# A change to a kernel

A Trainium2 kernel in Tile for eight cores. Each change is traced through the code before it is run; then its result is given, and at the end why.

## The inputs

From the reference program:

~~~python
D_MODEL = 1024
BATCH = 1
SEQ = 1024
DEPTH = 1
CHUNK = 64
HEAD_DIM = 64
D_A = 384
HEADS_A = D_A // HEAD_DIM
D_B = 256
HEADS_B = D_B // HEAD_DIM
D_C = 384
HEADS_C = D_C // HEAD_DIM
D_MIX = D_A + D_B + D_C
IN_COLS = 2 * D_A + 3 * D_B + 2 * D_C
CONV_A_WIDTH = 31
CONV_B_WIDTH = 3
SG_BLOCK = 128
PEER_HEADS = 8
D_KEY = 256
N_KEYS = 128
N_EXPERTS = N_KEYS * N_KEYS
TOPK = 16
PEER_BLOCK = 128
PLE_DIM = 256
EPS = 1e-6
kernel_name = "hybrid_conv_sgmlp_peer_trunk"
_drawn_inputs = setup_float32
def setup_float32(seed: int = 0) -> dict:
    key = jax.random.key(0)
    ks = jax.random.split(key, 24)
    L, D = DEPTH, D_MODEL
    nrm = lambda k, shp, sc: jax.random.normal(k, shp, jnp.float32) * sc
    gain = lambda k, shp: 1.0 + 0.05 * jax.random.normal(k, shp, jnp.float32)
    return {
        "x": nrm(ks[0], (BATCH, SEQ, D), 1.0),
        "p": nrm(ks[1], (DEPTH, BATCH, SEQ, PLE_DIM), 1.0),
        "g_mix": gain(ks[2], (L, D)),
        "w_in": nrm(ks[3], (L, D, IN_COLS), D ** -0.5),
        "conv_a_w": nrm(ks[4], (L, CONV_A_WIDTH, D_A), CONV_A_WIDTH ** -0.5),
        "conv_a_b": nrm(ks[5], (L, D_A), 0.02),
        "ln_a_g": gain(ks[6], (L, D_A)),
        "ln_a_b": nrm(ks[7], (L, D_A), 0.02),
        "conv_b_w": nrm(ks[8], (L, CONV_B_WIDTH, D_B), CONV_B_WIDTH ** -0.5),
        "ln_c_g": gain(ks[9], (L, D_C)),
        "ln_c_b": nrm(ks[10], (L, D_C), 0.02),
        "w_s": nrm(ks[11], (L, HEADS_C, SG_BLOCK, SG_BLOCK), 0.5 * SG_BLOCK ** -0.5),
        "b_s": gain(ks[12], (L, HEADS_C, SG_BLOCK)),
        "w_out": nrm(ks[13], (L, D_MIX, D), D_MIX ** -0.5),
        "g_ffn": gain(ks[14], (L, D)),
        "w_q": nrm(ks[15], (L, D, PEER_HEADS * D_KEY), D ** -0.5),
        "sub_keys": nrm(ks[16], (L, PEER_HEADS, 2, N_KEYS, D_KEY // 2), (D_KEY // 2) ** -0.5),
        "expert_u": nrm(ks[17], (L, N_EXPERTS, D), D ** -0.5),
        "expert_v": nrm(ks[18], (L, N_EXPERTS, D), 0.1),
        "g_ple": gain(ks[19], (L, D)),
        "w_pe": nrm(ks[20], (L, PLE_DIM, D), PLE_DIM ** -0.5),
        "w_pg": nrm(ks[21], (L, D, D), D ** -0.5),
        "g_final": gain(ks[22], (D,)),
    }
def setup_float32(seed=0):
    import zlib
    import numpy as np
    out = dict(_drawn_inputs(seed))
    spreads = {}
    factors = {'conv_a_b': 4.803,
     'ln_a_g': 3.258,
     'ln_a_b': 8.0,
     'ln_c_g': 5.779,
     'ln_c_b': 23.134,
     'b_s': 2.678,
     'g_ffn': 6.657,
     'g_ple': 38.203}
    for name, (base, spread) in spreads.items():
        noise = np.random.default_rng([zlib.crc32(name.encode()), seed]).standard_normal(out[name].shape)
        drawn = base * np.exp(spread * noise) if base else spread * noise
        out[name] = __import__('jax').numpy.asarray(drawn.astype(out[name].dtype))
    for name, factor in factors.items():
        out[name] = (out[name] * factor).astype(out[name].dtype)
    return out
def setup_inputs():
    return {k: jnp.asarray(v).astype(jnp.bfloat16) for k, v in setup_float32(0).items()}
~~~

## The kernel

This version passes the check below.

~~~python
import concourse.bass as bass
from concourse import mybir
F32 = mybir.dt.float32
BF16 = mybir.dt.bfloat16
I32 = mybir.dt.int32
ACT = mybir.ActivationFunctionType
ALU = mybir.AluOpType
AX = mybir.AxisListType
EPS = 1e-6
ET = mybir.EngineType
GROUPS = [list(range(8))]
def input_shard_spec():
    ax = ("core_a", "core_b", "hbm")
    return {
        "p": (None, None, ax, None),
        "expert_u": (None, ax, None),
        "expert_v": (None, ax, None),
    }
SEGS = [(0, 1, 16), (1, 1, 8), (2, 1, 5), (3, 1, 4), (4, 1, 3), (5, 3, 2), (8, 8, 1)]
NCAND = sum(a * b for _, a, b in SEGS)
def kernel(tc, ins, outs):
    nc = tc.nc
    V, S, G, T, Y = nc.vector, nc.scalar, nc.gpsimd, nc.tensor, nc.sync
    out = outs[0]
    pid = Y.partition_id()
    vpid = V.partition_id()
    with (
        tc.sbuf_pool(name="big", bufs=1) as big,
        tc.sbuf_pool(name="cst", bufs=1) as cst,
        tc.sbuf_pool(name="wk", bufs=2) as wk,
        tc.psum_pool(name="pmm", bufs=4) as pmm,
        tc.psum_pool(name="ptp", bufs=2) as ptp,
        tc.psum_pool(name="pg", bufs=2) as pg,
        tc.manual_schedule(engines={ET.PE, ET.Activation, ET.DVE, ET.SP}),
    ):
        B_IN, B_OUT, B_TMP, B_U, B_V, B_N, B_G = 0, 36864, 53248, 69632, 102400, 135168, 151552
        off = {"t": B_TMP, "v": B_V}
        lim = {"t": B_TMP + 16384, "v": B_V + 32768}
        off["g"], lim["g"] = B_G, B_G + 16384
        def tmp(shape, dt_, name, where="t"):
            n = 4 if dt_ in (F32, I32) else 2
            for d in shape[1:]:
                n *= d
            n = (n + 31) // 32 * 32
            o = off[where]
            off[where] = o + n
            assert off[where] <= lim[where], name
            return big.tile(shape, dt_, name=name, offset=o)
        wr = tmp([8, 12, 4, 32], BF16, "wr", "v")
        V.memset(wr[:].rearrange("a g j c -> a (g j c)"), 0.0)
        mhalf = cst.tile([128, 8], F32, name="mhalf")
        V.memset(mhalf[:], -0.5)
        first = cst.tile([128, 1], BF16, name="first")
        S.activation(first[:], mhalf[:, 0:1], ACT.Square)
        ident = cst.tile([128, 128], BF16, name="ident")
        G.memset(ident[:], 1.0)
        G.affine_select(out=ident[:], in_=ident[:], compare_op=ALU.is_equal, fill=0.0, base=0,
                        pattern=[[-1, 128]], channel_multiplier=1)
        m8 = cst.tile([32, 8], F32, name="m8")
        V.memset(m8[:], 1.0)
        V.memset(m8[:, 0:1], 0.0)
        ones1 = cst.tile([1, 128], BF16, name="ones1")
        V.memset(ones1[:], 1.0)
        warm = cst.tile([128, 512], BF16, name="warm")
        V.memset(warm[:], 0.0)
        def keep_warm(num, n=512):
            pw = ptp.tile([128, n], F32, name="tp")
            for _ in range(num):
                T.matmul(pw[:], lhsT=warm[:, 0:128], rhs=warm[:, 0:n], start=True, stop=True)
        keep_warm(12)
        xm = cst.tile([128, 1024], BF16, name="xm")
        xh = tmp([32, 1024], BF16, "xh")
        Y.dma_start(out=xm[:], in_=ins["x"][0, bass.ds(pid * 128, 128), :])
        Y.dma_start(
            out=xh[:],
            in_=ins["x"][0].rearrange("(c r) d -> c r d", r=32)[bass.ds((pid * 4 + 31) % 32, 1)].rearrange(
                "o r d -> (o r) d"
            ),
        )
        rowsA = tmp([8, 128], BF16, "rowsA")
        rowsB = tmp([20, 128], BF16, "rowsB")
        rowsC = tmp([16, 128], BF16, "rowsC")
        S.dma_start(out=rowsA[:], in_=ins["g_mix"][0].rearrange("(c f) -> c f", f=128))
        w_in = big.tile([128, 8, 2304], BF16, name="w_in", offset=B_IN)
        wsrc = ins["w_in"][0].rearrange("(k p) c -> p k c", p=128)
        cab = tmp([1, 384], BF16, "cab")
        bsrow = tmp([6, 128], BF16, "bsrow")
        lng = tmp([128, 384], BF16, "lng")
        lnb = tmp([128, 384], BF16, "lnb")
        ws_n = tmp([128, 6, 128], BF16, "ws_n")
        Y.dma_start(out=w_in[:, :, 0:384], in_=wsrc[:, :, 0:384])
        for j in range(4):
            nk = 8 if j < 3 else 7
            Y.dma_start(out=wr[0:nk, :, j, :], in_=ins["conv_a_w"][0][j : 31 : 4].rearrange("k (g c) -> k g c", c=32))
        Y.dma_start(out=w_in[:, :, 384:768], in_=wsrc[:, :, 384:768])
        Y.dma_start(out=cab[:], in_=ins["conv_a_b"][0:1, :])
        Y.dma_start(out=w_in[:, :, 1920:2304], in_=wsrc[:, :, 1920:2304])
        Y.dma_start(out=rowsB[0:6], in_=ins["conv_b_w"][0].rearrange("k (c f) -> (k c) f", f=128))
        Y.dma_start(out=rowsB[6:9], in_=ins["ln_a_g"][0].rearrange("(c f) -> c f", f=128))
        Y.dma_start(out=rowsB[9:12], in_=ins["ln_a_b"][0].rearrange("(c f) -> c f", f=128))
        Y.dma_start(out=rowsB[12:20], in_=ins["g_ffn"][0].rearrange("(c f) -> c f", f=128))
        Y.dma_start(out=ws_n[:], in_=ins["w_s"][0].rearrange("h i j -> (h i) j").rearrange("(p q) j -> p q j", q=6))
        Y.dma_start(out=w_in[:, :, 1536:1920], in_=wsrc[:, :, 1536:1920])
        Y.dma_start(out=bsrow[:], in_=ins["b_s"][0])
        Y.dma_start(out=lng[:], in_=ins["ln_c_g"][0].partition_broadcast(128))
        Y.dma_start(out=lnb[:], in_=ins["ln_c_b"][0].partition_broadcast(128))
        Y.dma_start(out=w_in[:, :, 1024:1536], in_=wsrc[:, :, 1024:1536])
        Y.dma_start(out=rowsC[0:8], in_=ins["g_ple"][0].rearrange("(c f) -> c f", f=128))
        Y.dma_start(out=rowsC[8:16], in_=ins["g_final"].rearrange("(c f) -> c f", f=128))
        Y.dma_start(out=w_in[:, :, 768:1024], in_=wsrc[:, :, 768:1024])
        w_out = big.tile([128, 8, 1024], BF16, name="w_out", offset=B_OUT)
        wosrc = ins["w_out"][0].rearrange("(k p) c -> p k c", p=128)
        for k0, k1 in ((5, 8), (3, 5), (0, 3)):
            Y.dma_start(out=w_out[:, k0:k1], in_=wosrc[:, k0:k1])
        usrc = ins["expert_u"][0].rearrange("(a b) d -> b a d", b=128)
        uns = []
        for a2 in range(5):
            un = wk.tile([128, 2, 1024], BF16, name="un", tag="st", bufs=5)
            uns.append(un)
            Y.dma_start(out=un[:], in_=usrc[:, 2 * a2 : 2 * a2 + 2, :])
        def rstd_of(ss, scale, eps, nm):
            shape = list(ss.shape)
            l = wk.tile(shape, F32, name="lnt_" + nm, bufs=1)
            V.tensor_scalar(l[:], ss, scale, eps, ALU.mult, ALU.add)
            r = wk.tile(shape, F32, name="rst_" + nm, bufs=1)
            G.tensor_tensor(r[:], l[:], mhalf[0 : shape[0], 0 : shape[1]], ALU.pow)
            return r
        sq = tmp([128, 1024], BF16, "sq")
        sqh = tmp([32, 1024], BF16, "sqh")
        ssx = wk.tile([128, 2, 2], F32, name="ssx")
        V.memset(ssx[:], 1.0)
        lo_, hi_ = slice(0, 512), slice(512, 1024)
        S.activation(sq[:, lo_], xm[:, lo_], ACT.Square, accum_out=ssx[:, 0, 0:1])
        S.activation(sqh[:, lo_], xh[:, lo_], ACT.Square, accum_out=ssx[0:32, 1, 0:1])
        V.scalar_tensor_tensor(sq[:, hi_], xm[:, hi_], 1.0, xm[:, hi_], ALU.mult, ALU.mult, accum_out=ssx[:, 0, 1:2])
        V.scalar_tensor_tensor(sqh[:, hi_], xh[:, hi_], 1.0, xh[:, hi_], ALU.mult, ALU.mult, accum_out=ssx[0:32, 1, 1:2])
        ssm = wk.tile([128, 2], F32, name="ssm")
        V.tensor_tensor(ssm[:], ssx[:, :, 0], ssx[:, :, 1], ALU.add)
        rmh = rstd_of(ssm[:], 1.0 / 1024, EPS, "m")
        rm, rh = rmh[:, 0:1], rmh[0:32, 1:2]
        tpA = ptp.tile([128, 8], BF16, name="tp")
        T.transpose(tpA[:], rowsA[:], ident[0:8, 0:8])
        keep_warm(5)
        colsA = cst.tile([128, 8], F32, name="colsA")
        V.tensor_copy(colsA[:], tpA[:])
        dgm = tmp([128, 128], BF16, "dgm")
        V.tensor_scalar(dgm[:], ident[:], rm, None, ALU.mult)
        rh2 = wk.tile([32, 1], F32, name="rh2")
        V.tensor_tensor(rh2[:], rh, m8[:, bass.ds(vpid, 1)], ALU.mult)
        dgh = tmp([32, 32], BF16, "dgh")
        V.tensor_scalar(dgh[:], ident[0:32, 0:32], rh2[:], None, ALU.mult)
        idr = cst.tile([128, 32], BF16, name="idr")
        for j in range(4):
            G.tensor_copy(idr[32 * j : 32 * j + 32, :], ident[32 * j : 32 * j + 32, 32 * j : 32 * j + 32])
        w4 = cst.tile([128, 12, 8], BF16, name="w4")
        colsB = cst.tile([128, 36], F32, name="colsB")
        lnh = cst.tile([128, 6], F32, name="lnh")
        hb = tmp([128, 1024], BF16, "hb")
        aT = tmp([128, 8, 160], BF16, "aT")
        tms = [pmm.tile([128, 4, 128], F32, name="mm") for _ in range(2)]
        for kk in range(8):
            T.matmul(tms[kk // 4][:, kk % 4, :], lhsT=xm[:, kk * 128 : (kk + 1) * 128], rhs=dgm[:], start=True, stop=True)
        th_ = pmm.tile([128, 8, 32], F32, name="mm")
        for k in range(8):
            T.matmul(th_[:, k, :], lhsT=xh[:, k * 128 : (k + 1) * 128], rhs=dgh[:], start=True, stop=True)
        keep_warm(3)
        V.tensor_tensor(aT[:, 0:4, 32:160], tms[0][:], colsA[:, 0:4].unsqueeze(2).to_broadcast([128, 4, 128]), ALU.mult)
        for k in range(4):
            S.mul(aT[:, 4 + k, 32:160], tms[1][:, k, :], colsA[:, 4 + k : 5 + k])
        V.tensor_tensor(aT[:, :, 0:32], th_[:], colsA[:, 0:8].unsqueeze(2).to_broadcast([128, 8, 32]), ALU.mult)
        dga = tmp([128, 12, 8, 32], BF16, "dga", "v")
        dgb = tmp([128, 6, 128], BF16, "dgb", "v")
        y4 = tmp([128, 12, 156], BF16, "y4", "v")
        def zT(tiles, n0, pool=pmm):
            ps = pool.tile([128, len(tiles), 160 - n0], F32, name="mm" if pool is pmm else "pgm")
            for i, m in enumerate(tiles):
                for k in range(8):
                    T.matmul(ps[:, i, :], lhsT=w_in[:, k, m * 128 : (m + 1) * 128], rhs=aT[:, k, n0:160],
                             start=(k == 0), stop=(k == 7))
            return ps
        yT = tmp([128, 8, 128], BF16, "yT", "v")
        off_ioi = off["g"]
        sg = tmp([128, 3, 160], F32, "sg", "g")
        ya = tmp([128, 3, 161], BF16, "ya", "v")
        G.memset(ya[:, :, 160:161], 0.0)
        pval = pmm.tile([128, 3, 160], F32, name="mm")
        pgate = pmm.tile([128, 3, 160], F32, name="mm")
        for c in range(3):
            for k in range(8):
                T.matmul(pval[:, c, :], lhsT=w_in[:, k, c * 128 : (c + 1) * 128], rhs=aT[:, k, :], start=(k == 0), stop=(k == 7))
        tw4 = ptp.tile([128, 12, 8], BF16, name="tp")
        for g in range(12):
            T.transpose(tw4[:, g, :], wr[:, g].rearrange("a j c -> a (j c)"), ident[0:8, 0:8])
        V.tensor_scalar(w4[:], tw4[:], 0.5, None, ALU.mult)
        def mkdga(c):
            V.tensor_tensor(dga[:, 4 * c : 4 * c + 4], w4[:, 4 * c : 4 * c + 4].unsqueeze(3).to_broadcast([128, 4, 8, 32]),
                            idr[:].unsqueeze(1).unsqueeze(1).to_broadcast([128, 4, 8, 32]), ALU.mult)
        mkdga(0)
        mkdga(1)
        for c in range(3):
            for k in range(8):
                T.matmul(pgate[:, c, :], lhsT=w_in[:, k, (3 + c) * 128 : (4 + c) * 128], rhs=aT[:, k, :], start=(k == 0), stop=(k == 7))
        for c in range(3):
            S.activation(sg[:, c, :], pgate[:, c, :], ACT.Tanh, scale=0.5)
            V.scalar_tensor_tensor(ya[:, c, 0:160], sg[:, c, :], 1.0, pval[:, c, :], ALU.add, ALU.mult)
        for i in range(16):
            q, j = i // 4, i % 4
            e = (V, S, V, G, V, S, V, V, G, V, S, V, V, G, V, V)[i]
            dst = y4[32 * j : 32 * j + 32].rearrange("p (c q) t -> p q c t", q=4)[:, q]
            src = ya[32 * q : 32 * q + 32, :, j + 2 : j + 158]
            if e is S:
                S.copy(dst, src)
            else:
                e.tensor_copy(dst, src)
        mkdga(2)
        pv = pmm.tile([128, 384], F32, name="mm")
        for k in range(8):
            T.matmul(pv[:], lhsT=aT[:, k, 32:160], rhs=w_in[:, k, 1920:2304], start=(k == 0), stop=(k == 7))
        sel = cst.tile([6, 3, 128], BF16, name="sel")
        G.memset(sel[:], 1.0)
        for ci in range(3):
            for cond in (0, 1):
                G.affine_select(
                    out=sel[:, ci, :], in_=sel[:, ci, :], compare_op=ALU.is_ge, fill=0.0,
                    base=128 * ci if cond == 0 else 63 - 128 * ci,
                    pattern=[[1, 128]] if cond == 0 else [[-1, 128]],
                    channel_multiplier=-64 if cond == 0 else 64,
                )
        na = tmp([128, 384], BF16, "na", "v")
        vn = tmp([128, 384], BF16, "vn", "v")
        za = tmp([128, 3, 128], F32, "za", "g")
        tha = tmp([128, 3, 128], F32, "tha", "g")
        def gn_stats(pt, nm, nh, inv=True):
            st = wk.tile([128, nh, 6], F32, name="st" + nm, bufs=1)
            mv = wk.tile([128, nh, 2], F32, name="mv" + nm, bufs=1)
            for q in range(nh):
                V.bn_stats(st[:, q, :], pt[:, q * 64 : (q + 1) * 64])
            for q in range(nh):
                V.bn_aggr(mv[:, q, :], st[:, q, :])
            return mv, rstd_of(mv[:, :, 1], 1.0, EPS, nm) if inv else None
        def gn_apply(pt, dst, mv, r, nh):
            for q in range(nh):
                V.tensor_scalar(dst[:, q * 64 : (q + 1) * 64], pt[:, q * 64 : (q + 1) * 64],
                                mv[:, q, 0:1], r[:, q : q + 1], ALU.subtract, ALU.mult)
        def conv_a(c, pool):
            pc = pool.tile([128, 128], F32, name="pgm" if pool is pg else "mm")
            T.matmul(pc[:], lhsT=ones1[:], rhs=cab[:, c * 128 : (c + 1) * 128], start=True, stop=False, skip_group_check=True)
            for q in range(4):
                for k in range(8):
                    T.matmul(pc[:, 32 * q : 32 * q + 32], lhsT=y4[:, 4 * c + q, 4 * k : 4 * k + 128],
                             rhs=dga[:, 4 * c + q, k, :], start=False, stop=(k == 7), skip_group_check=True)
            return pc
        def branch_a_end(c):
            ta = ptp.tile([128, 128], BF16, name="tp")
            T.transpose(ta[:], na[:, c * 128 : (c + 1) * 128], ident[:])
            S.activation(tha[:, c, :], ta[:], ACT.Tanh, scale=lnh[:, c : c + 1], bias=lnh[:, 3 + c : 4 + c])
            V.tensor_scalar(za[:, c, :], ta[:], lnh[:, c : c + 1], lnh[:, 3 + c : 4 + c], ALU.mult, ALU.add)
            V.scalar_tensor_tensor(yT[:, c, :], tha[:, c, :], 1.0, za[:, c, :], ALU.add, ALU.mult)
        pu = zT((12, 13, 14), 32)
        pc0 = conv_a(0, pg)
        wsT = tmp([128, 6, 128], BF16, "wsT", "v")
        tw = ptp.tile([128, 6, 128], BF16, name="tp")
        for q in range(6):
            T.transpose(tw[:, q, :], ws_n[:, q, :], ident[:])
        tpB = ptp.tile([128, 20], BF16, name="tp")
        T.transpose(tpB[:], rowsB[:], ident[0:20, 0:20])
        uTs = wk.tile([128, 3, 128], BF16, name="uTs", bufs=1)
        S.copy(uTs[:], pu[:])
        mv0, r0_ = gn_stats(pc0[:], "a0", 2)
        mvv, _ = gn_stats(pv[:], "v", 6, False)
        rv = rstd_of(mvv[:, :, 1], 1.0, EPS, "v")
        nmv = wk.tile([128, 6], F32, name="nmv", bufs=1)
        G.tensor_tensor(nmv[:], mvv[:, :, 0], rv[:], ALU.mult)
        G.tensor_scalar(nmv[:], nmv[:], -1.0, None, ALU.mult)
        pc1 = conv_a(1, pg)
        S.copy(wsT[:].rearrange("j h i -> j (h i)").rearrange("j (p q) -> j q p", q=6), tw[:])
        mv1, r1_ = gn_stats(pc1[:], "a1", 2)
        pc2 = conv_a(2, pmm)
        gn_apply(pc0[:], na[:, 0:128], mv0, r0_, 2)
        V.tensor_copy(colsB[:, 0:20], tpB[:])
        for i in range(6):
            V.tensor_scalar(dgb[:, i, :], ident[:], colsB[:, i : i + 1], None, ALU.mult)
        mv2, r2_ = gn_stats(pc2[:], "a2", 2)
        V.memset(wsT[64:128, :, 0:64], 0.0)
        V.tensor_scalar(lnh[:], colsB[:, 6:12], 0.5, None, ALU.mult)
        gn_apply(pc1[:], na[:, 128:256], mv1, r1_, 2)
        pcg = zT((8, 9), 30)
        cg = tmp([128, 2, 130], F32, "cg", "g")
        S.copy(cg[:], pcg[:])
        for q in range(6):
            vs = slice(q * 64, (q + 1) * 64)
            S.activation(vn[:, vs], pv[:, vs], ACT.Identity, bias=nmv[:, q : q + 1], scale=rv[:, q : q + 1])
        pxb = zT((10, 11), 30, pg)
        yb = tmp([128, 2, 130], BF16, "yb", "v")
        V.tensor_tensor(yb[:], cg[:], pxb[:], ALU.mult)
        V.tensor_tensor(vn[:], vn[:], lng[:], ALU.mult)
        V.tensor_tensor(vn[:], vn[:], lnb[:], ALU.add)
        gn_apply(pc2[:], na[:, 256:384], mv2, r2_, 2)
        branch_a_end(0)
        pbg = zT((6, 7), 32)
        h = cst.tile([128, 1024], F32, name="h")
        ss2 = wk.tile([128, 2], F32, name="ss2", bufs=1)
        phs = [pmm.tile([128, 512], F32, name="mm") for _ in range(2)]
        def hmm(n, ks, first, last):
            for i, k in enumerate(ks):
                T.matmul(phs[n][:], lhsT=yT[:, k, :], rhs=w_out[:, k, n * 512 : (n + 1) * 512],
                         start=(first and i == 0), stop=(last and i == len(ks) - 1), skip_group_check=True)
        pcb = pg.tile([128, 2, 128], F32, name="pgm")
        for c in range(2):
            for k in range(3):
                T.matmul(pcb[:, c, :], lhsT=dgb[:, 2 * k + c, :], rhs=yb[:, c, k : 128 + k],
                         start=(k == 0), stop=(k == 2))
        for n in range(2):
            T.matmul(phs[n][:], lhsT=ident[:], rhs=xm[:, n * 512 : (n + 1) * 512], start=True, stop=False, skip_group_check=True)
        pmx = pg.tile([128, 3, 128], F32, name="pgm")
        for c in range(3):
            T.matmul(pmx[:, c, :], lhsT=sel[:, c, :], rhs=bsrow[:], start=True, stop=False, skip_group_check=True)
            for q in range(2):
                hd = 2 * c + q
                T.matmul(pmx[q * 64 : (q + 1) * 64, c, :], lhsT=vn[:, hd * 64 : (hd + 1) * 64], rhs=wsT[:, hd, :],
                         start=False, stop=True, skip_group_check=True)
        V.tensor_tensor(yT[:, 5:8, :], uTs[:], pmx[:], ALU.mult)
        branch_a_end(1)
        branch_a_end(2)
        bg = wk.tile([128, 2, 128], F32, name="bg", bufs=1)
        S.copy(bg[:], pbg[:])
        for n in range(2):
            hmm(n, (5, 6, 7), False, False)
        V.tensor_tensor(yT[:, 3:5, :], bg[:], pcb[:], ALU.mult)
        tpC = ptp.tile([128, 16], BF16, name="tp")
        T.transpose(tpC[:], rowsC[:], ident[0:16, 0:16])
        V.tensor_copy(colsB[:, 20:36], tpC[:])
        un = big.tile([128, 2, 1024], BF16, name="un5", offset=B_IN)
        uns.append(un)
        Y.dma_start(out=un[:], in_=usrc[:, 10:12, :])
        kn = big.tile([128, 16, 128], BF16, name="kn", offset=32768)
        Y.dma_start(out=kn[:], in_=ins["sub_keys"][0].rearrange("h s (kb j) d -> (h s kb) j d", j=16))
        uT = big.tile([128, 16, 8, 128], BF16, name="uT", offset=B_U)
        def u_transpose(n, pool):
            tu = pool.tile([128, 8, 128], BF16, name="tp" if pool is ptp else "mm" if pool is pmm else "pgm")
            for k in range(8):
                T.transpose(tu[:, k, :], uns[n // 2][:, n % 2, k * 128 : (k + 1) * 128], ident[:])
            def evict(e):
                if e is S:
                    S.copy(uT[:, n], tu[:])
                else:
                    V.tensor_copy(uT[:, n], tu[:])
            return evict
        for n in range(2):
            hmm(n, (3, 4), False, False)
        for n in range(2):
            hmm(n, (0, 1), False, False)
        for n in range(2):
            hmm(n, (2,), False, True)
        S.activation(sq[:, 0:512], phs[0][:], ACT.Square, accum_out=ss2[:, 0:1])
        V.tensor_copy(hb[:, 512:1024], phs[1][:])
        V.scalar_tensor_tensor(sq[:, 512:1024], hb[:, 512:1024], 1.0, hb[:, 512:1024], ALU.mult, ALU.mult, accum_out=ss2[:, 1:2])
        S.copy(hb[:, 0:512], phs[0][:])
        evs = [u_transpose(n, (pmm, pmm, ptp, ptp)[n]) for n in range(4)]
        ssf = wk.tile([128, 1], F32, name="ssf")
        V.tensor_tensor(ssf[:], ss2[:, 0:1], ss2[:, 1:2], ALU.add)
        rf = rstd_of(ssf[:], 1.0 / 1024, EPS, "f")
        evs[0](V)
        evs[1](S)
        evs[2](S)
        dgf = tmp([128, 128], BF16, "dgf")
        V.tensor_scalar(dgf[:], ident[:], rf[:], None, ALU.mult)
        evs[3](V)
        nfo = tmp([128, 8, 128], BF16, "nfo", "g")
        for pool, ks in ((pg, (0, 1, 2, 3)), (pg, (4, 5, 6)), (pmm, (7,))):
            tn = pool.tile([128, len(ks), 128], F32, name="pgm" if pool is pg else "mm")
            for i, kk in enumerate(ks):
                T.matmul(tn[:, i, :], lhsT=hb[:, kk * 128 : (kk + 1) * 128], rhs=dgf[:], start=True, stop=True)
            for i, kk in enumerate(ks):
                if len(ks) == 3:
                    S.mul(nfo[:, kk, :], tn[:, i, :], colsB[:, 12 + kk : 13 + kk])
                elif i == 0:
                    V.tensor_tensor(nfo[:, kk : kk + len(ks), :], tn[:],
                                    colsB[:, 12 + kk : 12 + kk + len(ks)].unsqueeze(2).to_broadcast([128, len(ks), 128]), ALU.mult)
        nfa = big.tile([128, 8, 8, 128], BF16, name="nfa", offset=B_N)
        with tc.collective(replica_groups=GROUPS, shared_outs=[nfa[:]], sems=1) as cc:
            inc = cc.remote_dma_broadcast_einops(nfa[:].rearrange("p r k t -> p r (k t)"), nfo[:].rearrange("p k t -> p (k t)"),
                                                 remote_sem=cc.sems[0], repeat="R p f -> S p R f")
            cc.wait_inc(cc.sems[0], inc, acquire=[nfa[:]])
        w_q = big.tile([128, 8, 2048], BF16, name="w_q", offset=B_V)
        G.tensor_copy(w_q[0:1, 0, 0:1], nfo[0:1, 7, 0:1])
        wqs = ins["w_q"][0].rearrange("(k p) c -> p k c", p=128)
        for q in range(4):
            Y.dma_start(out=w_q[:, :, q * 512 : (q + 1) * 512], in_=wqs[:, :, q * 512 : (q + 1) * 512])
            if 0 < q < 3:
                un = wk.tile([128, 2, 1024], BF16, name="un", tag="st", bufs=5)
                uns.append(un)
                Y.dma_start(out=un[:], in_=usrc[:, 10 + 2 * q : 12 + 2 * q, :])
        for n in range(2):
            sl = slice(n * 512, (n + 1) * 512)
            V.tensor_copy(h[:, sl], phs[n][:])
        eng = (S, V, S, V, V)
        for n in range(4, 12):
            u_transpose(n, (pmm, ptp, ptp, pmm, pg, pg)[(n - 4) % 6])(eng[n % 5])
        KT = tmp([128, 16, 8, 16], BF16, "KT", "g")
        for q in range(2):
            tk = ptp.tile([128, 8, 128], BF16, name="tp")
            for i in range(8):
                T.transpose(tk[:, i, :], kn[:, q * 8 + i, :], ident[:])
            src = tk[:].rearrange("p j (m b) -> p m b j", m=16)
            if q == 0:
                S.copy(KT[:, :, :, 0:8], src)
            else:
                V.tensor_copy(KT[:, :, :, 8:16], src)
        lo = sq
        G.tensor_tensor(lo[:], h[:], hb[:], ALU.subtract)
        hTf = cst.tile([128, 8, 128], F32, name="hTf")
        for q in range(2):
            thf = pmm.tile([128, 4, 128], F32, name="mm")
            for k in range(4):
                kk = q * 4 + k
                for i, src in enumerate((hb, lo)):
                    T.matmul(thf[:, k, :], lhsT=src[:, kk * 128 : (kk + 1) * 128], rhs=ident[:], start=(i == 0), stop=(i == 1))
            if q == 0:
                S.copy(hTf[:, 0:4, :], thf[:])
            else:
                V.tensor_copy(hTf[:, 4:8, :], thf[:])
        iobt = cst.tile([128, 128, 8], BF16, name="iobt")
        G.iota(iobt[:], pattern=[[1, 128], [0, 8]], base=0, channel_multiplier=0, allow_small_or_imprecise_dtypes=True)
        ioi = big.tile([128, 16, 128], BF16, name="ioi", offset=off_ioi)
        off["g"] = max(off["g"], off_ioi + 4096)
        G.iota(ioi[:], pattern=[[1, 16], [0, 128]], base=0, channel_multiplier=0, allow_small_or_imprecise_dtypes=True)
        io32 = tmp([128, 4, 128], I32, "io32", "g")
        G.iota(io32[:], pattern=[[0, 4], [1, 128]], base=0, channel_multiplier=0)
        pat = cst.tile([128, NCAND], I32, name="pat")
        o = 0
        for i0, ni, nj in SEGS:
            G.iota(pat[:, o : o + ni * nj], pattern=[[16, ni], [1, nj]], base=i0 * 16, channel_multiplier=0)
            o += ni * nj
        gel = big.tile([128, 16, 1024], BF16, name="gel", offset=B_IN)
        ucount = [0]
        def u_tile(num=1):
            for _ in range(num):
                i = ucount[0]
                ucount[0] += 1
                if i >= 32:
                    return
                hf, a = i // 16, i % 16
                pu_ = pmm.tile([128, 512], F32, name="mm")
                parts = ((0, 64),) if hf == 0 else ((64, 48), (112, 16))
                o = 0
                for t0, n in parts:
                    for k in range(8):
                        T.matmul(pu_[:, o : o + 8 * n].rearrange("p (r t) -> p r t", r=8), lhsT=uT[:, a, k, :],
                                 rhs=nfa[:, :, k, t0 : t0 + n], start=(k == 0), stop=(k == 7))
                    o += 8 * n
                S.activation(gel[:, a, hf * 512 : (hf + 1) * 512], pu_[:], ACT.Gelu_apprx_tanh)
        u_tile(3)
        w_pe = big.tile([128, 2, 1024], BF16, name="w_pe", offset=32768)
        Y.dma_start(out=w_pe[:], in_=ins["w_pe"][0].rearrange("(k p) c -> p k c", p=128))
        off["k"], lim["k"] = B_OUT, B_OUT + 32768
        semb = tmp([128, 8, 2, 128], F32, "semb", "k")
        qT = tmp([128, 16, 128], BF16, "qT", "k")
        v16 = cst.tile([128, 8, 2, 16], F32, name="v16")
        for g4 in range(4):
            pq = pg.tile([128, 4, 128], F32, name="pgm")
            for i in range(4):
                m = g4 * 4 + i
                for k in range(8):
                    T.matmul(pq[:, i, :], lhsT=w_q[:, k, m * 128 : (m + 1) * 128], rhs=nfo[:, k, :],
                             start=(k == 0), stop=(k == 7))
            S.copy(qT[:, g4 * 4 : g4 * 4 + 4, :], pq[:])
            u_tile()
            if g4 > 1:
                u_transpose(8 + 2 * g4, ptp)(S)
                u_transpose(9 + 2 * g4, ptp)(V)
            pss = pg.tile([128, 4, 128], F32, name="pgm")
            for i in range(4):
                m = g4 * 4 + i
                T.matmul(pss[:, i, :], lhsT=qT[:, m, :], rhs=KT[:, m].rearrange("p b j -> p (b j)"), start=True, stop=True)
            h0 = g4 * 2
            V.scalar_tensor_tensor(
                semb[:, h0 : h0 + 2].rearrange("p r s k -> p (r s) k").bitcast(I32), pss[:].bitcast(I32), -128, io32[:],
                ALU.bitwise_and, ALU.bitwise_or)
            pairs = [(h0 + i // 2, i % 2) for i in range(4)]
            mrs = []
            for hh, s in pairs:
                V.max(v16[:, hh, s, 0:8], semb[:, hh, s, :])
            for hh, s in pairs:
                mr = wk.tile([128, 128], F32, name="mr", bufs=4)
                V.match_replace(mr[:], v16[:, hh, s, 0:8], semb[:, hh, s, :], -3.0e38)
                mrs.append(mr)
            for (hh, s), mr in zip(pairs, mrs):
                V.max(v16[:, hh, s, 8:16], mr[:])
        u_tile()
        vw = big.tile([128, 16, 1024], BF16, name="vw", offset=B_V)
        vsrc = ins["expert_v"][0].rearrange("(a b) d -> b a d", b=128)
        for q in range(2):
            Y.dma_start(out=vw[:, q * 8 : q * 8 + 8], in_=vsrc[:, q * 8 : q * 8 + 8])
        tab_i = tmp([128, 8, 2, 16], I32, "tab_i", "k")
        V.tensor_scalar(tab_i[:], v16[:].bitcast(I32), 127, None, ALU.bitwise_and)
        tabx = tmp([128, 2, 16, 8, 16], BF16, "tabx", "k")
        u_tile(2)
        for s in range(2):
            S.copy(tabx[:, s], tab_i[:, :, s, :].rearrange("p h i -> p i h").unsqueeze(3).to_broadcast([128, 16, 8, 16]))
        cand = tmp([128, 8, NCAND], F32, "cand", "k")
        o = 0
        for i0, ni, nj in SEGS:
            V.tensor_tensor(
                cand[:, :, o : o + ni * nj].rearrange("p h (i j) -> p h i j", i=ni),
                v16[:, :, 0, i0 : i0 + ni].unsqueeze(3).to_broadcast([128, 8, ni, nj]),
                v16[:, :, 1, 0:nj].unsqueeze(2).to_broadcast([128, 8, ni, nj]),
                ALU.add,
            )
            o += ni * nj
        V.scalar_tensor_tensor(cand[:].bitcast(I32), cand[:].bitcast(I32), -256,
                               pat[:].unsqueeze(1).to_broadcast([128, 8, NCAND]), ALU.bitwise_and, ALU.bitwise_or)
        tv = tmp([128, 8, 16], F32, "tv", "k")
        mr2 = tmp([128, 8, NCAND], F32, "mr2", "k")
        for r in range(8):
            V.max(tv[:, r, 0:8], cand[:, r, :])
        for r in range(8):
            V.match_replace(mr2[:, r, :], tv[:, r, 0:8], cand[:, r, :], -3.0e38)
        for r in range(8):
            V.max(tv[:, r, 8:16], mr2[:, r, :])
        u_tile(3)
        ge = tmp([128, 8, 16], F32, "ge", "k")
        V.tensor_tensor(ge[:], tv[:], tv[:, :, 0:1].to_broadcast([128, 8, 16]), ALU.subtract)
        S.activation(ge[:], ge[:], ACT.Exp)
        pi = tmp([128, 2, 8, 16], I32, "pi", "k")
        V.tensor_scalar(pi[:, 0], tv[:].bitcast(I32), 240, 4, ALU.bitwise_and, ALU.logical_shift_right)
        V.tensor_scalar(pi[:, 1], tv[:].bitcast(I32), 15, None, ALU.bitwise_and)
        pib = tmp([128, 2, 8, 16], BF16, "pib", "k")
        V.tensor_copy(pib[:], pi[:])
        kT = cst.tile([128, 3, 128], BF16, name="kT")
        gsum = wk.tile([128, 8], F32, name="gsum")
        gcp = tmp([128, 8, 16], BF16, "gcp", "k")
        eqs, pes_ = [], []
        for s in range(2):
            eq = big.tile([128, 16, 128], BF16, name="eq%d" % s, offset=B_OUT + s * 4096)
            eq4 = eq[:].rearrange("p i (h k) -> p i h k", h=8)
            V.tensor_tensor(eq4, pib[:, s].unsqueeze(1).to_broadcast([128, 16, 8, 16]),
                            ioi[:].rearrange("p i (h k) -> p i h k", h=8), ALU.is_equal)
            V.tensor_tensor(eq4, eq4, tabx[:, s], ALU.mult)
            V.tensor_tensor(eq[:, 0:8, :], eq[:, 0:8, :], eq[:, 8:16, :], ALU.add)
            eqs.append(eq)
        V.tensor_reduce(gsum[:], ge[:], AX.X, ALU.add)
        V.reciprocal(gsum[:], gsum[:])
        V.tensor_tensor(gcp[:], ge[:], gsum[:].unsqueeze(2).to_broadcast([128, 8, 16]), ALU.mult)
        u_tile(2)
        for s in range(2):
            pe_ = ptp.tile([128, 128], F32, name="tp")
            for i in range(8):
                T.matmul(pe_[:], lhsT=eqs[s][:, i, :], rhs=ident[:], start=(i == 0), stop=(i == 7))
            V.tensor_copy(kT[:, s, :], pe_[:])
        pgt = ptp.tile([128, 128], BF16, name="tp")
        T.transpose(pgt[:], gcp[:].rearrange("p h k -> p (h k)"), ident[:])
        V.tensor_copy(kT[:, 2, :], pgt[:])
        u_tile()
        grv = big.tile([128, 4, 8, 512], BF16, name="grv", offset=B_OUT)
        gcs = [big.tile([128, 8, 16, 32], BF16, name="gc%d" % (c % 2), offset=B_G + (c % 2) * 8192) for c in range(4)]
        def act_mult(c, a0, a1):
            gsrc = grv[:, c].rearrange("p r (a t) -> p a r t", a=16)[:, a0:a1]
            for col, tg, t0, s0, n in {
                0: ((0, 64, 0, 0, 32),), 1: ((0, 64, 32, 0, 32),), 2: ((512, 48, 0, 0, 32),),
                3: ((512, 48, 32, 0, 16), (896, 16, 0, 16, 16)),
            }[c]:
                gv = gel[:, a0:a1, col : col + 8 * tg].rearrange("p a (r t) -> p a r t", r=8)[:, :, :, t0 : t0 + n]
                V.tensor_tensor(gv, gv, gsrc[:, :, :, s0 : s0 + n], ALU.mult)
        ohs = {}
        def build_oh(j):
            oh = wk.tile([128, 2, 128, 8], BF16, name="oh", tag="st", bufs=5)
            tt = j * 8
            def bc(i):
                return kT[:, i, tt : tt + 8].unsqueeze(1).to_broadcast([128, 128, 8])
            V.tensor_tensor(oh[:, 0], iobt[:], bc(0), ALU.is_equal)
            if j % 2 == 1:
                G.tensor_tensor(oh[:, 0], oh[:, 0], bc(2), ALU.mult)
            else:
                V.tensor_tensor(oh[:, 0], oh[:, 0], bc(2), ALU.mult)
            V.tensor_tensor(oh[:, 1], iobt[:], bc(1), ALU.is_equal)
            ohs[j] = oh
        def use_oh(j):
            oh = ohs[j]
            c, b8 = j // 4, j % 4
            gcv = gcs[c][:].rearrange("p s a t -> p (s a) t")
            for q in range(2):
                pgm = pg.tile([128, 4, 128], F32, name="pgm")
                for t in range(4):
                    T.matmul(pgm[:, t, :], lhsT=oh[:, 1, :, q * 4 + t], rhs=oh[:, 0, :, q * 4 + t], start=True, stop=True)
                t0 = b8 * 8 + q * 4
                S.copy(gcv[:, :, t0 : t0 + 4], pgm[:].rearrange("p t a -> p a t"))
        with tc.collective(replica_groups=GROUPS, shared_outs=[grv[:, c] for c in range(4)], sems=4) as cc:
            build_oh(0)
            build_oh(1)
            for j in range(16):
                if j + 2 < 16:
                    build_oh(j + 2)
                use_oh(j)
                if j % 4 == 3:
                    c = j // 4
                    inc = cc.remote_dma_broadcast_einops(
                        grv[:, c], gcs[c][:].rearrange("p s a t -> p s (a t)"),
                        remote_sem=cc.sems[c], rearrange="R P S F -> S P R F")
                    cc.wait_inc(cc.sems[c], inc, acquire=[grv[:, c]])
                if j == 9 or j == 13:
                    c = (j - 9) // 4
                    act_mult(c, 0, 8)
                    act_mult(c, 8, 16)
                u_tile()
        done = 0
        while ucount[0] < 32:
            u_tile()
        for c in (2, 3):
            for q in range(4):
                act_mult(c, q * 4, q * 4 + 4)
        off["l"], lim["l"] = B_OUT, B_OUT + 32768
        pn = tmp([128, 256], BF16, "pn", "l")
        Y.dma_start(out=pn[:], in_=ins["p"][0, 0])
        w_pg = big.tile([128, 8, 1024], BF16, name="w_pg", offset=B_U)
        Y.dma_start(out=w_pg[:], in_=ins["w_pg"][0].rearrange("(k p) c -> p k c", p=128))
        pT = tmp([128, 2, 128], BF16, "pT", "l")
        pesT = tmp([128, 8, 128], F32, "pesT", "l")
        onec = cst.tile([128, 1], BF16, name="onec")
        V.memset(onec[:], 1.0 / 1024)
        onesf = tmp([64, 128], F32, "onesf", "l")
        V.memset(onesf[:], 1.0)
        def late_weights(part):
            if part == 0:
                tp2 = ptp.tile([128, 2, 128], BF16, name="tp")
                for k in range(2):
                    T.transpose(tp2[:, k, :], pn[:, k * 128 : (k + 1) * 128], ident[:])
                V.tensor_copy(pT[:], tp2[:])
            elif part < 3:
                m0 = (part - 1) * 4
                pp = pg.tile([128, 4, 128], F32, name="pgm")
                for m in range(4):
                    for k in range(2):
                        T.matmul(pp[:, m, :], lhsT=w_pe[:, k, (m0 + m) * 128 : (m0 + m + 1) * 128], rhs=pT[:, k, :],
                                 start=(k == 0), stop=(k == 1))
                S.mul(pesT[:, m0 : m0 + 4, :], pp[:], 0.5)
            else:
                for k in range((part - 3) * 4, (part - 3) * 4 + 4):
                    if k % 2 == 0:
                        S.mul(w_pg[:, k, :], w_pg[:, k, :], colsB[:, 20 + k : 21 + k])
                    else:
                        V.tensor_scalar(w_pg[:, k, :], w_pg[:, k, :], colsB[:, 20 + k : 21 + k], None, ALU.mult)
        groups = [(0, 64), (64, 48), (112, 16)]
        psd, prc, o_ = [], [], 0
        for gi, (t0, n) in enumerate(groups):
            psd.append(big.tile([128, 8, 8, n], BF16, name="psd%d" % gi, offset=B_U + 16384 + o_))
            prc.append(big.tile([128, 8, 8 * n], BF16, name="prc%d" % gi, offset=B_N + o_))
            o_ += 128 * n
        oa = big.tile([128, 8, 1024], BF16, name="oa", offset=B_G)
        nT = tmp([128, 8, 128], BF16, "nT", "l")
        outv = out[0].rearrange("(r p) d -> p r d", p=128)
        def v_tile(gi, dt_):
            t0, n = groups[gi]
            po = pmm.tile([128, 8, n], F32, name="mm")
            for a in range(16):
                T.matmul(po[:].rearrange("p r t -> p (r t)"), lhsT=vw[:, a, dt_ * 128 : (dt_ + 1) * 128],
                         rhs=gel[:, a, t0 * 8 : (t0 + n) * 8], start=(a == 0), stop=(a == 15))
            if dt_ % 2 == 0 or gi == 2:
                S.copy(psd[gi][:, :, dt_, :], po[:])
            else:
                V.tensor_copy(psd[gi][:, :, dt_, :], po[:])
        def v_send(gi, cc):
            inc = cc.remote_dma_broadcast_einops(prc[gi][:], psd[gi][:].rearrange("p r k t -> p r (k t)"),
                                                 remote_sem=cc.sems[gi], rearrange="R P S F -> S P R F")
            cc.wait_inc(cc.sems[gi], inc, acquire=[prc[gi][:]])
        def tail(gi, cc):
            t0, n = groups[gi]
            ts_ = slice(t0, t0 + n)
            hg_ = hTf[:, :, ts_]
            nTg = nT[:, :, ts_]
            nm = "g%d" % gi
            sqb = tmp([128, 8, n], BF16, "sqb" + nm, "l")
            if gi < 2:
                side = tmp([128, 8 * n], F32, "side" + nm, "l")
                G.tensor_tensor(side[:], prc[gi][:, 6, :], prc[gi][:, 7, :], ALU.add)
                G.tensor_tensor(side[:], side[:], prc[gi][:, 5, :], ALU.add)
                for r in range(5):
                    V.tensor_tensor(hg_, hg_, prc[gi][:, r, :].rearrange("p (k t) -> p k t", k=8), ALU.add)
                    if r == 2:
                        yield
                add_ = side[:].rearrange("p (k t) -> p k t", k=8)
            else:
                ps = pg.tile([128, 8, n], F32, name="pgm")
                for r in range(8):
                    T.matmul(ps[:].rearrange("p k t -> p (k t)"), lhsT=ident[:], rhs=prc[gi][:, r, :],
                             start=(r == 0), stop=(r == 7))
                add_ = ps[:]
            V.tensor_tensor(nTg, hg_, add_, ALU.add)
            S.activation(sqb[:], nTg, ACT.Square)
            if gi < 2:
                V.tensor_tensor(hg_, hg_, add_, ALU.add)
            yield
            if gi == 2:
                pz_ = pg.tile([128, 8, n], F32, name="pgm")
                pz = [(pz_, 0)] * 2
            else:
                pz = [(pg.tile([128, 4, n], F32, name="pgm"), 0), (pmm.tile([128, 4, n], F32, name="mm"), 4)]
            def gates(ms):
                for m in ms:
                    pt_, b_ = pz[m // 4]
                    for k in range(8):
                        T.matmul(pt_[:, m - b_, :], lhsT=w_pg[:, k, m * 128 : (m + 1) * 128], rhs=nT[:, k, ts_],
                                 start=(k == 0), stop=(k == 7))
            if gi == 2:
                gates(range(0, 1))
            pss = ptp.tile([n, 1], F32, name="tp")
            for k in range(8):
                T.matmul(pss[:], lhsT=sqb[:, k, :], rhs=onec[:], start=(k == 0), stop=(k == 7))
            sse = wk.tile([n, 1], F32, name="sse" + nm, bufs=1)
            V.tensor_scalar(sse[:], pss[:], 4.0, 4.0 * EPS, ALU.mult, ALU.add)
            rp = wk.tile([n, 1], F32, name="rp" + nm, bufs=1)
            G.tensor_tensor(rp[:], sse[:], mhalf[0:n, 0:1], ALU.pow)
            drp = tmp([n, n], F32, "drp" + nm, "l")
            if gi == 2:
                yield
                V.tensor_tensor(hg_, hg_, add_, ALU.add)
                gates(range(1, 4))
                yield
                gates(range(4, 7))
                V.tensor_scalar(drp[:], ident[0:n, 0:n], rp[:], None, ALU.mult)
                yield
            else:
                V.tensor_scalar(drp[:], ident[0:n, 0:n], rp[:], None, ALU.mult)
                yield
            rbc = tmp([128, n], F32, "rbc" + nm, "l")
            def spread():
                prb = ptp.tile([128, n], F32, name="tp")
                T.matmul(prb[:], lhsT=onesf[0:n, :], rhs=drp[:], start=True, stop=True)
                V.tensor_copy(rbc[:], prb[:])
            gt = tmp([128, 8, n], F32, "gt" + nm, "l")
            hgf = tmp([128, 8, n], BF16, "hgf" + nm, "l")
            def mult(a):
                pt_, b_ = pz[a.start // 4]
                V.tensor_tensor(gt[:, a], pt_[:, a.start - b_ : a.stop - b_], rbc[:].unsqueeze(1).to_broadcast([128, a.stop - a.start, n]), ALU.mult)
                S.activation(gt[:, a], gt[:, a], ACT.Tanh)
            def stt(a):
                V.scalar_tensor_tensor(gt[:, a], gt[:, a], 1.0, pesT[:, a, ts_], ALU.add, ALU.mult)
            def addh(a):
                V.tensor_tensor(hg_[:, a], hg_[:, a], gt[:, a], ALU.add)
                S.activation(sqb[:, a], hg_[:, a], ACT.Square)
            def fin():
                V.tensor_tensor(hgf[:], hg_, colsB[:, 28:36].unsqueeze(2).to_broadcast([128, 8, n]), ALU.mult)
            if gi == 2:
                spread()
                gates(range(7, 8))
                w = slice(0, 8)
                mult(w)
                yield
                stt(w)
                addh(w)
                fin()
            else:
                a, b = slice(0, 4), slice(4, 8)
                gates(range(0, 2))
                spread()
                gates(range(2, 4))
                mult(a)
                gates(range(4, 8))
                stt(a)
                mult(b)
                addh(a)
                yield
                stt(b)
                yield
                addh(b)
                yield
                fin()
            yield
            pse = ptp.tile([n, 1], F32, name="tp")
            for k in range(8):
                T.matmul(pse[:], lhsT=sqb[:, k, :], rhs=onec[:], start=(k == 0), stop=(k == 7))
            see = wk.tile([n, 1], F32, name="see" + nm, bufs=1)
            V.tensor_scalar(see[:], pse[:], EPS, None, ALU.add)
            re = wk.tile([n, 1], F32, name="re" + nm, bufs=1)
            G.tensor_tensor(re[:], see[:], mhalf[0:n, 0:1], ALU.pow)
            yield
            phos = [ptp.tile([n, 3, 128], BF16, name="tp"), pmm.tile([n, 5, 128], BF16, name="mm")]
            for k in range(8):
                T.transpose(phos[0][:, k, :] if k < 3 else phos[1][:, k - 3, :], hgf[:, k, :], ident[:])
            yield
            ob = tmp([n, 1024], BF16, "ob" + nm, "l")
            S.mul(ob[:, 0:384], phos[0][:].rearrange("p k d -> p (k d)"), re[:])
            V.tensor_scalar(ob[:, 384:1024], phos[1][:].rearrange("p k d -> p (k d)"), re[:], None, ALU.mult)
            inc = cc.remote_dma_broadcast_einops(oa[ts_], ob[:], remote_sem=cc.sems[3 + gi], repeat="R p f -> S p R f")
            cc.wait_inc(cc.sems[3 + gi], inc, acquire=[oa[ts_]])
            yield
            if gi == 1:
                Y.dma_start(out=outv[64:80], in_=oa[64:80])
                yield
                S.copy(oa[96:97, 0, 0:1], oa[96:97, 0, 0:1])
                Y.dma_start(out=outv[80:112], in_=oa[80:112])
            else:
                Y.dma_start(out=outv[ts_], in_=oa[ts_])
            yield
        with tc.collective(replica_groups=GROUPS, shared_outs=[p_[:] for p_ in prc] + [oa[:]], sems=6) as cc:
            for d in range(8):
                v_tile(0, d)
                if d >= 2 and d < 7:
                    late_weights(d - 2)
            v_send(0, cc)
            t_ = tail(0, cc)
            for d in range(8):
                v_tile(1, d)
                for _ in range((0, 1, 1, 1, 2, 1, 1, 0)[d]):
                    next(t_)
            v_send(1, cc)
            t1 = tail(1, cc)
            for d in range(8):
                v_tile(2, d)
                if d == 0:
                    next(t_)
                    next(t_)
                if d == 1:
                    next(t_)
                    next(t1)
                if d == 2:
                    next(t1)
                if d == 6:
                    next(t1)
            S.copy(oa[0:1, 0, 0:1], oa[0:1, 0, 0:1])
            v_send(2, cc)
            next(t_)
            t2 = tail(2, cc)
            next(t1)
            keep_warm(1)
            for t_ in (t2, t1, t1, t2, t1, t1, t2, t1, t2, t1, t1):
                next(t_)
            for t_ in (t2, t2, t2, t2, t2, t1, t2):
                next(t_)
~~~

## The check

Each version is built for the chip and then run in the instruction-level simulator with its race detector on. The run must end, and the outputs must be finite and agree with the reference within bounds. A version can fail by a data race, a semaphore race, a deadlock, NaN or inf, wrong values, a read of memory that it has not written, or a refusal by the build. The simulator fills memory that was never written with NaN and refuses most reads of bytes that still belong to an earlier tile. Tile gives a tile its slot at its first write; tiles of one tag take their slots in the order in which the code first writes them, while other ready work may be reordered; a deadlock over slots is found when the kernel is built.

## Change 1, to the kernel above

~~~diff
--- before.py
+++ after.py
@@ -185,9 +185,10 @@
         G.memset(ya[:, :, 160:161], 0.0)
         pval = pmm.tile([128, 3, 160], F32, name="mm")
         pgate = pmm.tile([128, 3, 160], F32, name="mm")
-        for c in range(3):
+        def pval_mm(c):
             for k in range(8):
                 T.matmul(pval[:, c, :], lhsT=w_in[:, k, c * 128 : (c + 1) * 128], rhs=aT[:, k, :], start=(k == 0), stop=(k == 7))
+        pval_mm(0)
         tw4 = ptp.tile([128, 12, 8], BF16, name="tp")
         for g in range(12):
             T.transpose(tw4[:, g, :], wr[:, g].rearrange("a j c -> a (j c)"), ident[0:8, 0:8])
@@ -197,6 +198,9 @@
                             idr[:].unsqueeze(1).unsqueeze(1).to_broadcast([128, 4, 8, 32]), ALU.mult)
         mkdga(0)
         mkdga(1)
+        mkdga(2)
+        pval_mm(1)
+        pval_mm(2)
         for c in range(3):
             for k in range(8):
                 T.matmul(pgate[:, c, :], lhsT=w_in[:, k, (3 + c) * 128 : (4 + c) * 128], rhs=aT[:, k, :], start=(k == 0), stop=(k == 7))
@@ -212,7 +216,6 @@
                 S.copy(dst, src)
             else:
                 e.tensor_copy(dst, src)
-        mkdga(2)
         pv = pmm.tile([128, 384], F32, name="mm")
         for k in range(8):
             T.matmul(pv[:], lhsT=aT[:, k, 32:160], rhs=w_in[:, k, 1920:2304], start=(k == 0), stop=(k == 7))
@@ -256,6 +259,11 @@
             S.activation(tha[:, c, :], ta[:], ACT.Tanh, scale=lnh[:, c : c + 1], bias=lnh[:, 3 + c : 4 + c])
             V.tensor_scalar(za[:, c, :], ta[:], lnh[:, c : c + 1], lnh[:, 3 + c : 4 + c], ALU.mult, ALU.add)
             V.scalar_tensor_tensor(yT[:, c, :], tha[:, c, :], 1.0, za[:, c, :], ALU.add, ALU.mult)
+        mvv, _ = gn_stats(pv[:], "v", 6, False)
+        rv = rstd_of(mvv[:, :, 1], 1.0, EPS, "v")
+        nmv = wk.tile([128, 6], F32, name="nmv", bufs=1)
+        G.tensor_tensor(nmv[:], mvv[:, :, 0], rv[:], ALU.mult)
+        G.tensor_scalar(nmv[:], nmv[:], -1.0, None, ALU.mult)
         pu = zT((12, 13, 14), 32)
         pc0 = conv_a(0, pg)
         wsT = tmp([128, 6, 128], BF16, "wsT", "v")
@@ -267,13 +275,11 @@
         uTs = wk.tile([128, 3, 128], BF16, name="uTs", bufs=1)
         S.copy(uTs[:], pu[:])
         mv0, r0_ = gn_stats(pc0[:], "a0", 2)
-        mvv, _ = gn_stats(pv[:], "v", 6, False)
-        rv = rstd_of(mvv[:, :, 1], 1.0, EPS, "v")
-        nmv = wk.tile([128, 6], F32, name="nmv", bufs=1)
-        G.tensor_tensor(nmv[:], mvv[:, :, 0], rv[:], ALU.mult)
-        G.tensor_scalar(nmv[:], nmv[:], -1.0, None, ALU.mult)
         pc1 = conv_a(1, pg)
         S.copy(wsT[:].rearrange("j h i -> j (h i)").rearrange("j (p q) -> j q p", q=6), tw[:])
+        for q in range(6):
+            vs = slice(q * 64, (q + 1) * 64)
+            S.activation(vn[:, vs], pv[:, vs], ACT.Identity, bias=nmv[:, q : q + 1], scale=rv[:, q : q + 1])
         mv1, r1_ = gn_stats(pc1[:], "a1", 2)
         pc2 = conv_a(2, pmm)
         gn_apply(pc0[:], na[:, 0:128], mv0, r0_, 2)
@@ -283,21 +289,25 @@
         mv2, r2_ = gn_stats(pc2[:], "a2", 2)
         V.memset(wsT[64:128, :, 0:64], 0.0)
         V.tensor_scalar(lnh[:], colsB[:, 6:12], 0.5, None, ALU.mult)
+        V.tensor_tensor(vn[:], vn[:], lng[:], ALU.mult)
+        V.tensor_tensor(vn[:], vn[:], lnb[:], ALU.add)
         gn_apply(pc1[:], na[:, 128:256], mv1, r1_, 2)
         pcg = zT((8, 9), 30)
         cg = tmp([128, 2, 130], F32, "cg", "g")
         S.copy(cg[:], pcg[:])
-        for q in range(6):
-            vs = slice(q * 64, (q + 1) * 64)
-            S.activation(vn[:, vs], pv[:, vs], ACT.Identity, bias=nmv[:, q : q + 1], scale=rv[:, q : q + 1])
         pxb = zT((10, 11), 30, pg)
         yb = tmp([128, 2, 130], BF16, "yb", "v")
         V.tensor_tensor(yb[:], cg[:], pxb[:], ALU.mult)
-        V.tensor_tensor(vn[:], vn[:], lng[:], ALU.mult)
-        V.tensor_tensor(vn[:], vn[:], lnb[:], ALU.add)
         gn_apply(pc2[:], na[:, 256:384], mv2, r2_, 2)
         branch_a_end(0)
         pbg = zT((6, 7), 32)
+        pmx = pg.tile([128, 3, 128], F32, name="pgm")
+        for c in range(3):
+            T.matmul(pmx[:, c, :], lhsT=sel[:, c, :], rhs=bsrow[:], start=True, stop=False, skip_group_check=True)
+            for q in range(2):
+                hd = 2 * c + q
+                T.matmul(pmx[q * 64 : (q + 1) * 64, c, :], lhsT=vn[:, hd * 64 : (hd + 1) * 64], rhs=wsT[:, hd, :],
+                         start=False, stop=True, skip_group_check=True)
         h = cst.tile([128, 1024], F32, name="h")
         ss2 = wk.tile([128, 2], F32, name="ss2", bufs=1)
         phs = [pmm.tile([128, 512], F32, name="mm") for _ in range(2)]
@@ -312,13 +322,6 @@
                          start=(k == 0), stop=(k == 2))
         for n in range(2):
             T.matmul(phs[n][:], lhsT=ident[:], rhs=xm[:, n * 512 : (n + 1) * 512], start=True, stop=False, skip_group_check=True)
-        pmx = pg.tile([128, 3, 128], F32, name="pgm")
-        for c in range(3):
-            T.matmul(pmx[:, c, :], lhsT=sel[:, c, :], rhs=bsrow[:], start=True, stop=False, skip_group_check=True)
-            for q in range(2):
-                hd = 2 * c + q
-                T.matmul(pmx[q * 64 : (q + 1) * 64, c, :], lhsT=vn[:, hd * 64 : (hd + 1) * 64], rhs=wsT[:, hd, :],
-                         start=False, stop=True, skip_group_check=True)
         V.tensor_tensor(yT[:, 5:8, :], uTs[:], pmx[:], ALU.mult)
         branch_a_end(1)
         branch_a_end(2)
~~~

### Trace

1. Hunks in order.
 - `pval` loop becomes `pval_mm(c)`: c=0 before the `tw4` transposes, c=1,2 after `mkdga(1)`. Touches PSUM tag `mm`, `w_in`, `aT`.
 - `mkdga(2)` moves from after the `y4` copies to after `mkdga(1)`. Touches `dga[:, 8:12]`, `w4`, `idr`.
 - `gn_stats(pv…)`, `rv`, `nmv` move ahead of `pu`.
 - The six `vn` activations move to just after the `wsT` copy on ACT.
 - The `lng`/`lnb` operations on `vn` move before `gn_apply(pc1)` on DVE.
 - `pmx` allocation and matmuls move before `phs` and `pcb`. Touches tag `pgm`.

2. Does splitting `pval` harm accumulation? Its three regions are 160 fp32 each, 480 of the bank's 512 columns. c=0 runs k=0..7 with start at k=0 and stop at k=7; only then do c=1 and c=2 start. The Trainium skill's PSUM page says a first matmul clears the whole bank's written bits but not its data. Region 0 is complete by then, so its values survive. The transposes between them write `tw4`, a `tp` tile in another bank. No group is open across another start in the same bank.

3. Is `mkdga(2)` fed at its new place? `V.tensor_scalar(w4[:], tw4[:], 0.5…)` writes all twelve groups before `mkdga(0)`, and the `tw4` loop covers g=0..11. `idr` is written by four earlier `G.tensor_copy` lines. The destination `dga[:, 8:12]` is first read by `conv_a(2, pmm)`, much later. The bytes are already allocated and disjoint from `y4` and `ya`, as `tmp` offsets only grow. DVE waits on PE for `tw4`, which needs only `pval_mm(0)` and the `wr` loads ahead of it; the wait is not circular.

4. Tag `mm`, four slots, order of first writes: `tms[0]`, `tms[1]`, `th_`, `pval`, `pgate`, `pv`, `pu`, `pc2`, `pcg`, `pbg`, `phs[0]`, `phs[1]`. That sequence is unchanged.
 - `pv` needs the `S.mul(aT…)` reads of `tms[1]`, early on ACT.
 - `pc2` needs the Tanh reads of `pgate`, early on ACT.
 - `pbg` needs `pu` free: the last reader is `S.copy(uTs)`, ahead of the `vn` activations on ACT.
 - `phs[0]` needs the `vn` activations, which free `pv`; `phs[1]` needs `S.copy(cg[:], pcg[:])`, which frees `pcg`. Neither depends on `phs`.

5. Tag `pgm`, two slots: `pc0` s0, `pc1` s1, `pxb` s0, and now `pmx` s1, `pcb` s0 (these two swap). Could PE block for ever at `pmx`? It waits for `gn_apply(pc1…)` to free s1, for `vn` after the `lnb` add, and for `wsT` after `V.memset(wsT[64:128, :, 0:64], 0.0)`. All of these DVE lines precede the `yb` multiply; none reads `pmx` or any PE product issued after `pmx`. `pcb` needs the `yb` multiply, the reader of `pxb`, also earlier. Next the first `tn` takes s1, freed by `V.tensor_tensor(yT[:, 5:8, :], uTs[:], pmx[:]…)`; the second takes s0, freed by the `yT[:, 3:5]` multiply. Both lie ahead on DVE. The slot question ends without a cycle.

6. The moved statistics: `gn_stats`, `rstd_of` and `pv` are defined above the new call. DVE waits for `pv`'s matmuls, which PE issues before `pu`. The `stv`, `mvv`, `lnt_v`, `rst_v` and `nmv` names are their own tags, so `bufs=1` collides with nothing. GpSimd touches only SBUF here.

7. The `vn` activations: ACT order is `uTs` copy, `wsT` copy, `vn`, `cg` copy. Their scale and bias come from G, which depends on DVE's stats, which depend on PE's `pv`; ACT's later `cg` copy is not in that chain. DVE then reads `vn`, `lng`, `lnb`; the latter are loaded by DMAs issued at the start. First trip q=0 writes columns 0:64, q=3 192:256, q=5 320:384, so all 384 are written before the multiply. Tile orders these accesses across engines. ACT reads `pv` only after DVE's statistics on it, so no bank clash arises there.

8. `pmx` content: for c=0, `sel` starts 128 columns over all partitions, then q=0 adds on 0:64 and q=1 on 64:128 with start False. c=1 and c=2 repeat at their own columns. Bits cleared by a later c hit finished columns. `sel` and `bsrow` are written earlier. `pcb` and the identity `phs` matmuls are in other banks, so their order after `pmx` does not change sums. `uTs` is unchanged.

9. Forecast: no fault found. The riskiest new access is PE reading `vn` for `pmx` earlier; it is closed by `V.tensor_tensor(vn[:], vn[:], lnb[:], ALU.add)`, which now stands before `gn_apply(pc1…)`, with Tile's dependency on it. A pass is expected, with the same arithmetic in a new order.

Verdict before the run: it passes the check (chance of passing: 91 in 100).

### Result

The version passed the check.

## Why change 1 passed

A near version read memory that it had not written, or went out of bounds:

~~~text
concourse.bass_interp.WorkerFailure: Worker process crashed during simulation: 1 (exit code 1), 2 (exit code 1), 3 (exit code 1), 4 (exit code 1), 5 (exit code 1), 6 (exit code 1), 7 (exit code 1), 8 (exit code 1)
Worker 1 raised RuntimeError: Attempt to read data for sbuf tensor vn_379 (id: 54) accessed memory that's uninitialized
(The other workers' errors are in this exception's `raised`, and on stderr.)
~~~

From that version to this one:

~~~diff
--- before.py
+++ after.py
@@ -278,4 +278,7 @@
         pc1 = conv_a(1, pg)
         S.copy(wsT[:].rearrange("j h i -> j (h i)").rearrange("j (p q) -> j q p", q=6), tw[:])
+        for q in range(6):
+            vs = slice(q * 64, (q + 1) * 64)
+            S.activation(vn[:, vs], pv[:, vs], ACT.Identity, bias=nmv[:, q : q + 1], scale=rv[:, q : q + 1])
         mv1, r1_ = gn_stats(pc1[:], "a1", 2)
         pc2 = conv_a(2, pmm)
@@ -292,7 +295,4 @@
         pcg = zT((8, 9), 30)
         cg = tmp([128, 2, 130], F32, "cg", "g")
-        for q in range(6):
-            vs = slice(q * 64, (q + 1) * 64)
-            S.activation(vn[:, vs], pv[:, vs], ACT.Identity, bias=nmv[:, q : q + 1], scale=rv[:, q : q + 1])
         S.copy(cg[:], pcg[:])
         pxb = zT((10, 11), 30, pg)
~~~

The easiest place to break was the order of the operations on `vn`. Its only first writers are the six `S.activation(vn[:, vs], pv[:, vs], ACT.Identity, …)` lines. Its first reader is `V.tensor_tensor(vn[:], vn[:], lng[:], ALU.mult)`, which the change moves ahead of `gn_apply(pc1[:], …)`. The rule comes from the code's order: dependencies follow the order in which instructions are traced, so a read written ahead of its writer has no producer to wait for.

Here the activations stand after the `wsT` copy, ahead of that multiply. They cover columns 0 to 384, and ordering by tile access makes DVE wait for ACT.

In the near version the loop still stood after `cg = tmp([128, 2, 130], F32, "cg", "g")`, later than both DVE operations. The message says `vn_379` "accessed memory that's uninitialized". The message does not name the instruction, but the reader is the `lng` multiply: it is the first line in the code that touches `vn`, and the `lnb` add, the activations and the `pmx` matmuls are all ordered after it. Moving that loop up is the only difference between the two versions.

The activations' operands are ready too: `mvv`, `rv` and `nmv` are computed before `pu`. The swapped `pgm` slots of `pmx` and `pcb` close without a cycle, as the DVE lines that release their slots come before the DVE lines that read `pmx` and `pcb`.

The trace in hindsight. The forecast was right. Step 7 decided it: it puts the six activations before the multiply and counts columns 0:64 to 320:384. Step 9 named the later PE read of `vn` as the riskiest access, while the near version's fault lies at the earlier DVE read that step 7 had closed.

Step 3 has one false phrase: the `tw4` wait "needs only `pval_mm(0)` and the `wr` loads ahead of it". The transposes also read `ident[0:8, 0:8]`, which GpSimd makes; that operand is ready without any moved line, so its conclusion stands.

The recount of step 5 agrees: `pmx` takes s1 and `pcb` s0. The pass settles the doubts about slot cycles and values in the simulator. The chip was not run.

To carry over. When a change moves an in-place update of a tile earlier, check that every line that first writes the tile has moved ahead of it in the code, over all its columns, along with the lines that produce those writers' operands.
